# A change to a kernel

A Trainium2 kernel in raw Bass. Each change is traced through the code before it is run; then its result is given, and at the end why.

## The inputs

From the reference program:

~~~python
D_MODEL = 1024
BATCH = 1
SEQ = 256
DEPTH = 2
CHUNK = 64
Q_BLOCK = 128
HEAD_DIM = 64
FOX_HEADS = 8
FOX_DIM = FOX_HEADS * HEAD_DIM
GLA_HEADS = 4
GLA_DK = 64
GLA_DV = 128
GLA_QK = GLA_HEADS * GLA_DK
GLA_V = GLA_HEADS * GLA_DV
GLA_RANK = 16
GLA_TAU = 16.0
MIX_WIDTH = FOX_DIM + GLA_V
IN_COLS = 3 * FOX_DIM + FOX_HEADS + 2 * GLA_QK + 2 * GLA_V + GLA_RANK
S5_GROUP = 16
S5_GROUPS = D_MODEL // S5_GROUP
S5_STATE = 64
D_FF = 2816
N_EXPERTS = 8
TOP_K = 2
EXPERT_FF = 2816
N_EVEN = (DEPTH + 1) // 2
N_ODD = DEPTH // 2
EPS = 1e-6
N_MIXERS = 2
D_PLE = 256
RMS_EPS = 1e-6
SSD_EXPAND = 2
SSD_D_INNER = SSD_EXPAND * D_MODEL
SSD_HEAD_DIM = 64
SSD_HEADS = SSD_D_INNER // SSD_HEAD_DIM
SSD_GROUPS = 8
SSD_D_STATE = 128
SSD_CONV = 5
SSD_CHUNK = 128
SSD_BC = SSD_GROUPS * SSD_D_STATE
SSD_CONV_DIM = SSD_D_INNER + 4 * SSD_BC
SSD_IN_DIM = SSD_D_INNER + SSD_CONV_DIM + 2 * SSD_HEADS
GRID_W = 64
NA_HEAD_DIM = 64
NA_HEADS = D_MODEL // NA_HEAD_DIM
NA_WIN_ROWS = 8
def setup_inputs(seed=0):
    out = dict(first_inputs(seed))
    for name, value in second_inputs(seed + 1).items():
        if name != "x":
            out[name + "_2"] = value
    return out
def setup_inputs(seed=0):
    import zlib
    import numpy as np
    out = dict(_drawn_inputs(seed))
    spreads = {}
    factors = {'e_gla_b2': 8.0,
     'e_gla_norm': 3.807,
     'o_norm_mix': 6.099,
     'o_mod_mix_b': 3.305,
     'o_lam_re': 64.0,
     'o_log_dt': 2.887,
     'o_b_re': 3.283,
     'o_c_re': 2.778,
     'o_c_im': 3.23,
     'ffn1_norm_2': 4.876,
     'mix_norm_2': 2.843,
     'ffn2_norm_2': 7.508,
     'ple_norm_2': 58.613,
     'ple_post_norm_2': 44.857,
     'ssd_d_2': 64.0,
     'ssd_norm_2': 3.977,
     'na_q_norm_2': 28.363,
     'na_k_norm_2': 28.62,
     'na_rpb_2': 64.0,
     'ssd_conv_b_2': 5.815}
    for name, (base, spread) in spreads.items():
        noise = np.random.default_rng([zlib.crc32(name.encode()), seed]).standard_normal(out[name].shape)
        drawn = base * np.exp(spread * noise) if base else spread * noise
        out[name] = __import__('jax').numpy.asarray(drawn.astype(out[name].dtype))
    for name, factor in factors.items():
        out[name] = (out[name] * factor).astype(out[name].dtype)
    return out
~~~

## The kernel

This version passes the check below. Parts that the changes do not touch are left out, as marked.

~~~python
import math
from contextlib import ExitStack
import concourse.bass as bass
from concourse import mybir
F32 = mybir.dt.float32
F32R = mybir.dt.float32r
I32 = mybir.dt.int32
U32 = mybir.dt.uint32
ALU = mybir.AluOpType
ACT = mybir.ActivationFunctionType
P = 128
D = 1024
T = 256
FF = 2816
KD = D // P
KF = FF // P
COLS = 256
SETS = 3
GU_UNITS = FF // COLS
DN_UNITS = D // COLS
E_EXP = 8
# ... lines 22 to 28 stand in the diff
class Unit:
    def __init__(self, c, v=0):
        self.c, self.v, self.r = c, v, c % SETS
    def at(self, d):
        return self.v * SETS + (self.c + d)
    def full(self):
        return self.v * 16 + 16 * (self.c // SETS + 1)
class Tally:
    def __init__(self, sem):
        self.sem, self.n, self.v = sem, 0, 0
    def up(self, ins):
        ins.then_inc(self.sem, 1)
        self.n += 1
    def wait(self, eng):
        eng.wait_ge(self.sem, self.v + self.n)
def program(nc, A, out, stages=ORDER):
    base, n_units = {}, 0
    for name in stages:
        base[name] = n_units
        n_units += STAGE_UNITS[name]
    ctx = ExitStack()
    def sb(name, shape, dt=F32):
        return ctx.enter_context(nc.sbuf_tensor(name, shape, dt))
    def sb_both(name, shape):
        with nc.sbuf_tensor(name + "_r", shape, F32R) as rounded:
            pass
        return sb(name, shape), rounded
    def sem(name):
        return ctx.enter_context(nc.semaphore(name))
    ring, ring_r = sb_both("ring", [P, 2 * SETS, 11 * COLS])
    xT = sb("xT", [P, KD, T])
# ... lines 60 to 68 stand in the diff
    window = sb("window", [P, 64])
    parity = sb("parity", [P, 10])
    s5c = sb("s5c", [P, 4, 32])
# ... lines 72 to 81 left out
    ones = sb("ones", [P, T])
    mirror = sb("mirror", [P, P])
    halves = sb("halves", [P, P])
# ... lines 85 to 91 stand in the diff
    c_raw_cols = sb("c_raw_cols", [P, KD])
    csil = sb("csil", [P, KD])
    small = sb("small", [P, 128])
    banks = [ctx.enter_context(nc.psum_tensor(f"bank{i}", [P, 512], F32)) for i in range(8)]
    bank_sum, bank_x = banks[7], banks[6]
    slot_full = [sem(f"slot_full{i}") for i in range(2 * SETS)]
    unit_done = sem("unit_done")
    evac = sem("evac")
    silu_ready = sem("silu_ready")
    sq_ready, sum_ready, std_ready, h_ready = (sem(s) for s in ("sq_ready", "sum_ready", "std_ready", "h_ready"))
# ... lines 102 to 107 left out
    vec_tr = sem("vec_tr")
    vec_ready = sem("vec_ready")
# ... lines 110 to 116 stand in the diff
     b_zero, b_exp, c_exp, bc_tr, bc_cp) = (sem(n) for n in (
        "prm_in", "s5_dt", "s5_expo", "s5_mag", "s5_red", "s5_sin", "s5_rows", "s5_tr", "s5_cols", "range_ready",
        "sin_ready", "tab_ready", "raw_in", "b_zero", "b_exp", "c_exp", "bc_tr", "bc_cp"))
    bu_ready, bu_turned, turned, scanned, back_c, w_ready, w_used, y_ready, y_read, y_gelu, glu_sig = (
        sem(n) for n in ("bu_ready", "bu_turned", "turned", "scanned", "back_c", "w_ready", "w_used", "y_ready", "y_read",
                         "y_gelu", "glu_sig"))
# ... lines 123 to 133 left out
        sem(n) for n in ("rpb_in", "qk_raw", "qk_sq", "qk_sum", "qk_std", "qk_ready"))
# ... lines 135 to 143 left out
        sem(n) for n in ("gla_scores", "gla_masked", "gla_out", "gla_sq", "gla_sum", "gla_std", "gla_done"))
    score_ready, score_max, prob_exp, prob_ready, prob_tr, prob_cp, head_out, heads_read = (
        sem(n) for n in ("score_ready", "score_max", "prob_exp", "prob_ready", "prob_tr", "prob_cp", "head_out", "heads_read"))
    xg_low, hid_turned, hid_high, hid_low = (sem(n) for n in ("xg_low", "hid_turned", "hid_high", "hid_low"))
    w_high, w_low, h_high, h_low, act_high, act_low = (
        sem(n) for n in ("w_high", "w_low", "h_high", "h_low", "act_high", "act_low"))
    v_chain, a_chain, p_chain = sem("v_chain"), sem("a_chain"), sem("p_chain")
    def w3(name, *idx):
        a = A[name]
        for i in idx:
            a = a[i]
        return a.rearrange("(k p) m -> p k m", p=P)
# ... lines 156 to 198 left out
    def x_whole():
        head = {}
        at, now, nx, blocks = {}, (x_ready, 1), 1, KD - 2
        before = dict(even_in="em", even_ffn="ef", s5_in="om", moe="of", final="final", ffn1_0="ffn1_0", ssd_in="mix_0",
# ... lines 203 to 217 left out
    def slot(u, s, kk, rounded=False):
        return (ring_r if rounded else ring)[:, 2 * u.r + s, 0:kk * COLS].rearrange("p (k m) -> p k m", m=COLS)
    def repeat(eng, first, count, body, outer=0):
# ... lines 221 to 229 left out
    def area(first, n, width=T):
        return arena[:, first * T:(first + n) * T].rearrange("p (k t) -> p k t", t=width)
    has = lambda name: name in stages
# ... lines 233 to 236 left out
    DH = 64
    fox_q, fox_k, fox_v = area(0, 4), area(4, 4), area(8, 4, 2 * T)
    gla_q, gla_k, gla_v, gla_g = area(12, 2), area(14, 2), area(16, 4, 2 * T), area(20, 4)
    gla_b, gla_qd = area(24, 2), area(26, 2)
    gla_kd = area(28, 6)
    gla_a = area(34, 6, 3 * P)
    gla_o, gla_osq = area(40, 4), area(44, 4)
    gate_in, gate_low, soft = area(48, 3), area(51, 1), area(52, 3)
# ... lines 245 to 253 stand in the diff
            self.first, self.heads, self.q, self.k, self.v, self.out = first, heads, q, k, v, out
            self.widths, self.mask, self.bias = widths, mask, bias
        def part(self, h):
            return slice(DH * (h % 2), DH * (h % 2) + DH)
        def span(self, a):
            return slice(self.widths[0] * a, self.widths[0] * a + self.widths[a])
    FOX = Attention(0, 8, fox_q, fox_k, fox_v, lambda j: act[:, j, :], (P, T),
# ... lines 261 to 289 left out
    HIGH, LOW = slice(0, P), slice(P, T)
# ... lines 291 to 314 left out
    def gate_up_high(stage, u, s):
        last = (base[stage] + GU_UNITS - 1) % SETS
        return high_area((MOE_HIGH if stage == "moe" else 0) + 16 * ((u.r - last - 1) % SETS) + KD * s, KD)
    def down_high(i, s, stage=None):
        return high_area((MOE_HIGH if stage == "moe" else 0) + 24 * (i % 2) + 11 * s, 11)
    def slots_before(stage, i):
        if stage == "moe":
            return i * 2
        return (i + (SPLIT.index(stage) * STAGE_UNITS[stage] + (STAGE_UNITS["moe"] if has("moe") else 0))) * 2
    def next_unit(u):
# ... lines 325 to 334 stand in the diff
        def both(layer, u, i, *mod):
            early(*mod)
# ... lines 337 to 357 left out
    with nc.Block() as block:
        @block.sync
        def _(sp):
# ... lines 361 to 363 left out
            def load(u, s, src):
                kk, m = src.shape[1], src.shape[2]
                sp.dma_start(slot(u, s, kk)[:, :, 0:m], src).then_inc(slot_full[2 * u.r + s], 16)
# ... lines 367 to 378 left out
            def freed(u):
                if u.c >= SETS or not isinstance(u.v, int):
                    sp.wait_ge(unit_done, u.at(1 - SETS))
            def columns(stage, w, count=None, first=0):
                def body(u, i):
                    freed(u)
                    for s in range(2):
                        load(u, s, w[:, :, bass.ds(i * (2 * COLS) + s * COLS, COLS)])
                if stage == "mod_em":
                    for i in range(6):
                        if i == SETS:
                            small_loads()
                        body(Unit(i), i)
                    return
                repeat(sp, base[stage] + first, count or STAGE_UNITS[stage], body)
# ... lines 394 to 401 left out
            def even_ffn():
# ... lines 403 to 412 left out
            def ffn(stage, w_gate, w_up, w_down):
                def body(u, i):
                    freed(u)
                    for s, w in enumerate((w_gate, w_up)):
                        load(u, s, w[:, :, bass.ds(i * COLS, COLS)])
                repeat(sp, base[stage], GU_UNITS, body)
                rows_halved(base[stage] + GU_UNITS, w_down, DN_UNITS)
# ... lines 420 to 436 stand in the diff
                    even_ffn()
                if stage in ("s5_in", "s5_glu", "s5_out"):
                    columns(stage, w3(dict(s5_in="o_w_in", s5_glu="o_w_glu", s5_out="o_w_o")[stage], 0))
                if stage == "moe":
                    first = base[stage]
                    kinds = [A[n][0].rearrange("e (k p) m -> e p k m", p=P) for n in ("o_exp_gate", "o_exp_up", "o_exp_down")]
                    with sp.Fori(0, E_EXP) as e:
# ... lines 444 to 450 left out
                        for i in range(DN_UNITS):
                            u = Unit(first + GU_UNITS + i, e * 5)
                            freed(u)
                            sp.sem_inc(down_freed, 1)
# ... lines 455 to 482 left out
        def _(pool):
# ... lines 484 to 538 left out
            def s5_cosines():
                for c in range(NS // 4):
# ... lines 541 to 544 left out
                    nc.gpsimd.tensor_scalar(t, t, -2.0, 1.0, ALU.mult, ALU.add).then_inc(tab_ready, 1)
            def s5_main():
# ... lines 547 to 549 left out
                for i in range(NS + 1):
# ... lines 551 to 555 left out
                    if i >= 1:
# ... lines 557 to 563 left out
                        nc.gpsimd.tensor_tensor(u1[:, 1, :], u1[:, 1, :], u2[:, 0, :], ALU.add).then_inc(w_ready, 1)
            def ssd():
                for g in range(9):
# ... lines 567 to 572 left out
                    if g >= 1:
                        j = g - 1
# ... lines 575 to 600 stand in the diff
                    s5_cosines()
                if stage == "s5_in":
# ... lines 603 to 606 left out
        def _(pe):
# ... lines 608 to 624 left out
            def banks_free(u):
                if u.c >= SETS or not isinstance(u.v, int):
                    pe.wait_ge(evac, u.at(1 - SETS))
            def wide(u, kk, rhs, ready=None):
                banks_free(u)
                for s in range(2):
                    pe.wait_ge(slot_full[2 * u.r + s], u.full())
                    w = slot(u, s, kk)
                    for t in range(2):
                        for k in range(kk):
                            if ready and s == t == 0:
                                ready(k)
                            i = mm(banks[2 * u.r + s][:, t * T:(t + 1) * T], w[:, k, t * P:(t + 1) * P], rhs(k),
                                   start=(k == 0), stop=(k == kk - 1))
                i.then_inc(unit_done, 1)
            def tokens_first(u, kk, lhs, width=COLS):
                banks_free(u)
                for s in range(2):
                    pe.wait_ge(slot_full[2 * u.r + s], u.full())
                    for a in range(2):
                        for k in range(kk):
                            i = mm(banks[2 * u.r + s][:, a * COLS:(a + 1) * COLS], lhs(k, a), slot(u, s, kk)[:, k, :],
                                   start=(k == 0), stop=(k == kk - 1))
                i.then_inc(unit_done, 1)
            def deep(u, kk, rhs, ready=None):
# ... lines 650 to 659 left out
                i.then_inc(unit_done, 1)
            def norm(name):
# ... lines 662 to 666 left out
                i.then_inc(sum_ready, 1)
# ... lines 668 to 672 left out
            def mod_sums(u, parts, bank):
                for s in range(2):
                    for t in range(2):
                        i = mm(bank[:, 2 * s + t:2 * s + t + 1], parts[:, s, t * P:(t + 1) * P], ones[:, 0:1],
                               start=True, stop=True)
                i.then_inc(unit_done, 1)
            def mod_em():
                pe.wait_ge(x_ready, 1)
                for i in range(6):
                    u = Unit(base["mod_em"] + i)
                    banks_free(u)
# ... lines 684 to 700 stand in the diff
                mod_in_ffn(pe, first, lambda u, i: wide(u, KD, h, ready if u.c == first else None), modulation,
                           lambda u, i: deep(u, KF, lambda k: act[:, k, :], hidden if i == 0 else None))
            def ffn(stage, name):
# ... lines 704 to 717 left out
                def gate_up(u, i):
# ... lines 719 to 729 left out
                    ins.then_inc(unit_done, 1)
# ... lines 731 to 735 left out
                def down(i):
# ... lines 737 to 747 left out
                    ins.then_inc(unit_done, 1)
# ... lines 749 to 752 left out
            def attention(at, banks_ready):
# ... lines 754 to 764 left out
                def turn(h):
                    g = at.first + h
                    pe.wait_ge(prob_ready, g + 1)
                    if h >= 2:
                        pe.wait_ge(prob_cp, g - 1)
                    bank = banks[2 + h % 2]
                    for a in range(2):
# ... lines 772 to 778 stand in the diff
                    g = at.first + h
                    pe.wait_ge(prob_cp, g + 1)
                    if h >= 4 and h % 2 == 0:
                        pe.wait_ge(heads_read, g // 2 - 1)
                    bank = banks[4 + (h // 2) % 2]
                    late = P if at.widths[0] == P else 0
                    mm(bank[at.part(h), 0:T], at.v[:, 0, h * DH:(h + 1) * DH], probsT[:, h % 2, 0:T], start=True, stop=False)
# ... lines 786 to 800 stand in the diff
                ready = h_of("em")
                u = Unit(first)
                banks_free(u)
                for s, n in ((0, 8), (1, 16)):
                    pe.wait_ge(slot_full[2 * u.r + s], u.full())
                    for k in range(KD):
                        if s == 0:
                            ready(k)
# ... lines 809 to 826 stand in the diff
                    kd = gla_kd[:, 2 * (i % 3):2 * (i % 3) + 2, :]
                    for hd in range(4):
                        part = slice(DH * (hd % 2), DH * (hd % 2) + DH)
                        q = gla_qd[part, hd // 2, i * GB:(i + 1) * GB]
                        for s in range(2 if i >= NB // 2 else 1):
                            col = i * GB if s == 0 else T + i * GB - P
# ... lines 833 to 845 left out
                attention(FOX, lambda: pe.wait_ge(gla_done, 1))
                pe.wait_ge(heads_read, n_fox // 2)
            def s5_prep():
# ... lines 849 to 852 left out
            def s5_in():
# ... lines 854 to 1174 left out
        def _(se):
# ... lines 1176 to 1202 left out
            def even_ffn():
# ... lines 1204 to 1208 left out
            def ffn(stage, name):
# ... lines 1210 to 1213 left out
                def down(i):
                    u = Unit(first + GU_UNITS + i)
                    se.wait_ge(unit_done, u.at(-1))
                    for s in range(2):
                        high_part(u, s, 11, down_high(i, s))
                def hidden(u, i):
                    se.wait_ge(evac, u.at(1))
                    pair = act[:, 2 * i:2 * i + 2, :] if isinstance(i, int) else act[:, bass.ds(i * 2, 2), :]
                    high = act_hi[:, 2 * i:2 * i + 2, :] if isinstance(i, int) else act_hi[:, bass.ds(i * 2, 2), :]
                    activation(high, pair, ACT.Copy).then_inc(act_high, 1)
                def step(u, i):
                    if u.c == first + GU_UNITS - 1:
                        down(0)
                    else:
                        se.wait_ge(unit_done, u.at(2 - SETS))
# ... lines 1229 to 1233 left out
                for k in range(KD):
                    se.wait_ge(h_ready, KD * H_BEFORE[name] + k + 1)
                    activation(h_hi[:, k, :], hT[:, k, :], ACT.Copy).then_inc(h_high, 1)
# ... lines 1237 to 1241 left out
            def silu(u):
                se.wait_ge(unit_done, u.at(1))
# ... lines 1244 to 1266 stand in the diff
                tally.up(activation(x[1], x[1], ACT.Exp, scale=-1.0))
                tally.wait(se)
                activation(x[1], x[1], ACT.Ln, bias=ones[0:p, 0:1]).then_inc(soft_ready, 1)
            def attention(at):
                def exps(h):
# ... lines 1272 to 1278 stand in the diff
                    g = at.first + h
                    se.wait_ge(prob_tr, g + 1)
                    if h >= 2:
                        se.wait_ge(head_out, g - 1)
                    n = sum(at.widths)
                    activation(probsT[:, h % 2, 0:n], banks[2 + h % 2][:, 0:n], ACT.Copy).then_inc(prob_cp, 1)
# ... lines 1285 to 1297 stand in the diff
                se.wait_ge(cols_in, 16 * (len(COL_LOADS) + 3))
                u = Unit(base[st])
                se.wait_ge(unit_done, u.at(1))
                activation(gate_in[0:8, 2, :], banks[2 * u.r][0:8, 0:T], ACT.Identity, bias=small[0:8, FB_COL:FB_COL + 1])\
                    .then_inc(gate_x, 1)
# ... lines 1303 to 1322 stand in the diff
                    se.wait_ge(key_raw, i + 1)
                    w = P if i < NB // 2 else T
                    kd = gla_kd[:, 2 * (i % 3):2 * (i % 3) + 2, 0:w]
# ... lines 1326 to 1333 stand in the diff
                    se.wait_ge(gla_out, 2 * j + 2)
                    activation(flat(gla_osq[:, 2 * j:2 * j + 2, :]), banks[4 + j][:, :], ACT.Square).then_inc(gla_sq, 1)
# ... lines 1336 to 1340 left out
            def s5_prep():
                se.wait_ge(prm_in, 48)
                activation(prm(3, 2), prm(2, 2), ACT.Exp).then_inc(s5_dt, 1)
                se.wait_ge(s5_expo, 1)
                activation(prm(6), prm(7), ACT.Exp).then_inc(s5_mag, 1)
                se.wait_ge(s5_red, 1)
                activation(prm(8), prm(5), ACT.Sin)
                activation(prm(9), prm(5), ACT.Sin, scale=0.5).then_inc(s5_sin, 1)
            def s5_tables():
                for c in range(NS // 4):
# ... lines 1351 to 1354 left out
                    activation(r, r, ACT.Sin, scale=0.5).then_inc(sin_ready, 1)
            def s5_in():
# ... lines 1357 to 1374 left out
            def s5_glu():
# ... lines 1376 to 1381 left out
            def moe():
# ... lines 1383 to 1440 left out
                def hidden_high(u, i, e):
                    se.wait_ge(hid_turned, e * GU_UNITS + (i + 1))
                    dst = act_r[:, 2 * i:2 * i + 2, HIGH] if isinstance(i, int) else act_r[:, bass.ds(i * 2, 2), HIGH]
# ... lines 1444 to 1496 left out
            def na():
# ... lines 1498 to 1506 left out
                for c in range(4):
                    u = Unit(first + c)
                    dst = (na_q, na_k)[c // 2]
# ... lines 1510 to 1564 left out
        def _(ve):
# ... lines 1566 to 1592 left out
            def mod_products(u, parts, before):
                for s in range(2):
                    ve.wait_ge(slot_full[2 * u.r + s], u.full())
                for k in range(KD):
                    for s in range(2):
                        w, c = slot(u, s, KD)[:, k, :], csil[:, k:k + 1]
                        if k == 0:
                            ins = nc.vector.tensor_scalar(parts[:, s, :], w, c, None, ALU.mult)
                        else:
                            ve.wait_ge(mod_dve, before + (2 * (k - 1) + s + 1))
# ... lines 1603 to 1608 stand in the diff
                dst, bias = ((mods[:, m, col:col + 4], vc[:, 2, 24 * m + col:24 * m + col + 4]) if isinstance(i, int) else
                             (mods[:, m, bass.ds(col, 4)], vc[:, 2, bass.ds(col + 24 * m, 4)]))
# ... lines 1611 to 1617 stand in the diff
                ve.wait_ge(csil_ready, 1)
# ... lines 1619 to 1629 left out
            def even_ffn():
                norm("ef")
                first = base["even_ffn"]
                def gate_up(u, i):
                    ve.wait_ge(silu_ready, i + (silus[0] + 1))
# ... lines 1635 to 1641 stand in the diff
                    ve.wait_ge(unit_done, u.at(1))
                    add_to_x(u, i, lambda k: mods[:, 1, 16 + k:17 + k])
# ... lines 1644 to 1647 left out
            def add_to_x(u, i, gate):
                x = xT[:, 2 * i:2 * i + 2, :].rearrange("p k t -> p (k t)")
                if not callable(gate):
                    nc.vector.scalar_tensor_tensor(out=x, in0=banks[u.r * 2][:, :], scalar=gate, in1=x,
                                                   op0=ALU.mult, op1=ALU.add).then_inc(evac, 1)
# ... lines 1653 to 1657 left out
                ins.then_inc(evac, 1)
            def gate_times_up(u, i):
                nc.vector.tensor_tensor(act[:, bass.ds(i * 2, 2), :].rearrange("p k t -> p (k t)"), silu_g[:, u.r, :],
                                        banks[2 * u.r + 1][:, :], ALU.mult).then_inc(evac, 1)
            def low_part(u, s, kk, high, before):
                ve.wait_ge(w_high, before + (s + 1))
                nc.vector.tensor_tensor(slot(u, s, kk, rounded=True), slot(u, s, kk), as_f(high), ALU.subtract).then_inc(w_low, 1)
            def ffn(stage, name, gate):
# ... lines 1666 to 1696 left out
                for i in range(DN_UNITS):
# ... lines 1698 to 1700 left out
                    ve.wait_ge(unit_done, u.at(1))
                    add_to_x(u, i, gate)
            def like(t, mask):
                return t.rearrange("p (b c) -> p b c", c=64) if len(mask.shape) == 3 else t
            def attention(at):
# ... lines 1706 to 1716 stand in the diff
                    nc.vector.tensor_scalar(row_max[:, h % 2, :], row_max[:, h % 2, :], -1.0, None, ALU.mult).then_inc(score_max, 1)
                def divide(h):
                    ve.wait_ge(prob_exp, at.first + h + 1)
# ... lines 1720 to 1726 stand in the diff
                    if step < at.heads:
# ... lines 1728 to 1738 stand in the diff
                tally.wait(ve)
# ... lines 1740 to 1745 stand in the diff
                tally.wait(ve)
# ... lines 1747 to 1752 left out
                for j in range(2):
                    b = gla_b[:, j, :].rearrange("p (n t) -> p n t", t=GB)
                    tally.up(nc.vector.tensor_tensor(gla_qd[:, j, :].rearrange("p (n t) -> p n t", t=GB), b,
# ... lines 1756 to 1761 stand in the diff
                    w = P if i < NB // 2 else T
# ... lines 1763 to 1767 left out
                def key(i):
# ... lines 1769 to 1771 left out
                    nc.vector.tensor_tensor(kd, kd, gla_k[:, :, 0:w], ALU.mult).then_inc(key_ready, 1)
                for i in range(3):
                    raw(i)
# ... lines 1775 to 1780 stand in the diff
                        raw(i + 3)
# ... lines 1782 to 1793 left out
                nc.vector.tensor_tensor(act[:, 4:8, :], gla_o[:, :, :], gla_g[:, :, :], ALU.mult).then_inc(gla_done, 1)
                attention(FOX)
            def s5_prep():
# ... lines 1797 to 1841 left out
            def s5_in():
# ... lines 1843 to 1898 left out
            def s5_glu():
# ... lines 1900 to 2108 left out
            def na():
# ... lines 2110 to 2112 left out
                for c in range(4):
# ... lines 2114 to 2119 left out
                    nc.vector.scalar_tensor_tensor(out=t, in0=t, scalar=gain, in1=rs[:, :], op0=ALU.mult, op1=ALU.mult).then_inc(qk_ready, 1)
                attention(NA)
            def out_product(stage, gate):
                for i in range(STAGE_UNITS[stage]):
                    u = Unit(base[stage] + i)
                    ve.wait_ge(unit_done, u.at(1))
# ... lines 2126 to 2131 left out
                    ins.then_inc(evac, 1)
            def ple(stage):
# ... lines 2134 to 2145 left out
                nc.vector.tensor_tensor(xT[:, :, :], xT[:, :, :], act[:, 8:16, :], ALU.add).then_inc(x_ready, 1)
            for stage in stages:
# ... lines 2148 to 2154 stand in the diff
                if stage == "even_out":
                    out_product(stage, lambda m: mods[:, 0, 16 + m:17 + m])
# ... lines 2157 to 2170 left out
                if stage == "ssd_out":
                    for i in range(4):
                        u = Unit(base[stage] + i)
                        ve.wait_ge(unit_done, u.at(1))
# ... lines 2175 to 2207 left out
~~~

## The check

Each version is built for the chip and then run in the instruction-level simulator with its race detector on. The run must end, and the outputs must be finite and agree with the reference within bounds. A version can fail by a data race, a semaphore race, a deadlock, NaN or inf, wrong values, a read of memory that it has not written, or a refusal by the build. The simulator fills memory that was never written with NaN and refuses most reads of bytes that still belong to an earlier tile.

## Change 1, to the kernel above

~~~diff
--- before.py
+++ after.py
@@ -22,7 +22,7 @@
 EPS = 1e-6
 NEG = -1e30
 STAGE_UNITS = dict(
-    mod_em=6, even_in=7, mod_ef=6, s5_prep=0, even_out=2, even_ffn=15 + 12, s5_tab=0, s5_in=2, s5_glu=2, s5_out=2,
+    mod_em=6, even_in=13, mod_ef=0, s5_prep=0, even_out=2, even_ffn=15 + 12, s5_tab=0, s5_in=2, s5_glu=2, s5_out=2,
     moe=15 * E_EXP, final=0, ffn1_0=15, ssd_in=17, ssd_out=4, ffn2_0=15, ple_0=4, ffn1_1=15, na_in=6, na_out=2,
     ffn2_1=15, ple_1=4)
 ORDER = list(STAGE_UNITS)
@@ -60,9 +60,9 @@
     hT, hT_r = sb_both("hT", [P, KD, T])
     sq, sq_r = sb_both("sq", [P, KD, T])
     act, act_r = sb_both("act", [P, KF, T])
-    store_area, store_area_r = sb_both("store_area", [P, 72 * T])
-    arena = store_area[:, 0:64 * T]
-    ptmp, rs = store_area[:, 64 * T:68 * T], store_area[:, 68 * T:72 * T]
+    store_area, store_area_r = sb_both("store_area", [P, 85 * T])
+    arena = store_area[:, 0:77 * T]
+    rs, ptmp = store_area[:, 77 * T:81 * T], store_area[:, 81 * T:85 * T]
     silu_g = sb("silu_g", [P, SETS, 2 * T])
     gla_w2 = sb("gla_w2", [16, T])
     ramp = sb("ramp", [P, T])
@@ -85,7 +85,7 @@
     causal = sb("causal", [P, 3, P])
     upper = sb("upper", [P, 3, P])
     lower = sb("lower", [P, 3, P])
-    vrows = sb("vrows", [P, 5, P])
+    vrows = store_area[:, 72 * T:72 * T + 5 * P].rearrange("p (t q) -> p t q", q=P)
     vc = sb("vc", [P, 5, P])
     mods = sb("mods", [P, 4, 24])
     gains = sb("gains", [P, 4, KD])
@@ -110,7 +110,6 @@
     csil_ready = sem("csil_ready")
     mod_ready = sem("mod_ready")
     mod_dve = sem("mod_dve")
-    mod_pool = sem("mod_pool")
     out_tr, out_cp, out_done = sem("out_tr"), sem("out_cp"), sem("out_done")
     cols_in = sem("cols_in")
     (prm_in, s5_dt, s5_expo, s5_mag, s5_red, s5_sin, s5_rows, s5_tr, s5_cols, range_ready, sin_ready, tab_ready, raw_in,
@@ -245,9 +244,11 @@
     fox_cum = area(55, 1)
     EVEN = [(1536, 8, 3080, 16), (1544, COLS, 1800, COLS), (2056, COLS, 2312, COLS), (0, COLS, 256, COLS),
             (512, COLS, 768, COLS), (1024, COLS, 1280, COLS), (2568, COLS, 2824, COLS)]
+    MIX_AT, EF_AT = (0, 1, 3, 5, 7, 9, 11), (2, 4, 6, 8, 10, 12)
     GB = 32
     NB = T // GB
-    probs, probsT = area(56, 4, 2 * T), area(60, 4, 2 * T)
+    PROBS = 4
+    probs, probsT = area(64, 8, 2 * T), area(60, 4, 2 * T)
     p_tok, pT = act[:, 16:18, :], act[:, 18:20, :]
     class Attention:
         def __init__(self, first, heads, q, k, v, out, widths, mask, bias):
@@ -325,10 +326,7 @@
         return Unit(u.c + 1, u.v)
     MOD_STEPS = 2 * KD
     em_parts = lambda i: area(2 * i, 2)
-    ef_parts = lambda i: sq[:, 2 * (i % 4):2 * (i % 4) + 2, :]
     ffn_mod_parts = lambda i: sq[:, 2 * i:2 * i + 2, :]
-    EF_AT = {1: 0, 2: 1, 3: 2, 6: 3, 7: 4, 8: 5}
-    ef_bank = lambda i: (bank_x, bank_sum)[i % 2]
     def mod_weights(name):
         return A[name][0].rearrange("(p k) m -> p k m", p=P)
     def mod_in_ffn(eng, first, gate_up, modulation, down, early=lambda *a: None):
@@ -420,17 +418,24 @@
             def ffn2(stage, name, i):
                 gu = w3(f"{name}_w_gu_2", i)
                 ffn(stage, gu[:, :, 0:FF], gu[:, :, FF:2 * FF], w3(f"{name}_w_down_2", i))
-            MODW = dict(mod_em="e_mod_mix_w", mod_ef="e_mod_ffn_w")
-            for stage in stages:
-                if stage in MODW:
-                    columns(stage, mod_weights(MODW[stage]))
-                if stage == "even_in":
-                    w = w3("e_w_in", 0)
-                    for i, (c0, n0, c1, n1) in enumerate(EVEN):
-                        u = Unit(base[stage] + i)
-                        freed(u)
+            def even_in():
+                w, mod = w3("e_w_in", 0), mod_weights("e_mod_ffn_w")
+                for at in range(STAGE_UNITS["even_in"]):
+                    u = Unit(base["even_in"] + at)
+                    freed(u)
+                    if at in MIX_AT:
+                        c0, n0, c1, n1 = EVEN[MIX_AT.index(at)]
                         load(u, 0, w[:, :, c0:c0 + n0])
                         load(u, 1, w[:, :, c1:c1 + n1])
+                    else:
+                        col = EF_AT.index(at) * 2 * COLS
+                        for s in range(2):
+                            load(u, s, mod[:, :, col + s * COLS:col + (s + 1) * COLS])
+            for stage in stages:
+                if stage == "mod_em":
+                    columns(stage, mod_weights("e_mod_mix_w"))
+                if stage == "even_in":
+                    even_in()
                 if stage == "even_out":
                     columns(stage, w3("e_w_o", 0))
                 if stage == "even_ffn":
@@ -575,26 +580,7 @@
                         pool.wait_ge(pair_read, 2 * j + 2)
                         y = arena[:, 2 * j * T:(2 * j + 2) * T].rearrange("p (k t) -> p k t", t=T)
                         nc.gpsimd.tensor_tensor(y, y, act[:, 2 * j:2 * j + 2, :], ALU.mult).then_inc(y_gated, 1)
-            def mod_ef():
-                for i in range(6):
-                    u = Unit(base["mod_ef"] + i)
-                    if i == 0:
-                        pool.wait_ge(sum_ready, 1)
-                    if i >= 4:
-                        pool.wait_ge(unit_done, base["mod_ef"] + i - 3)
-                    for s in range(2):
-                        w = slot(u, s, KD)
-                        pool.wait_ge(slot_full[2 * u.r + s], u.full())
-                        tally.up(nc.gpsimd.tensor_tensor(w, w, csil[:, :].rearrange("p (k m) -> p k m", m=1).to_broadcast([P, KD, COLS]),
-                                                         ALU.mult))
-                        for n in (4, 2):
-                            tally.wait(pool)
-                            tally.up(nc.gpsimd.tensor_tensor(w[:, 0:n, :], w[:, 0:n, :], w[:, n:2 * n, :], ALU.add))
-                        tally.wait(pool)
-                        nc.gpsimd.tensor_tensor(ef_parts(i)[:, s, :], w[:, 0, :], w[:, 1, :], ALU.add).then_inc(mod_pool, 1)
             for stage in stages:
-                if stage == "mod_ef":
-                    mod_ef()
                 if stage == "s5_prep":
                     s5_angles()
                 if stage == "s5_tab":
@@ -684,17 +670,21 @@
                     pe.wait_ge(mod_dve, MOD_STEPS * (i + 1))
                     mod_sums(u, em_parts(i), banks[2 * u.r])
             def mod_ef(i):
-                u = Unit(base["mod_ef"] + i)
-                pe.wait_ge(mod_pool, 2 * (i + 1))
-                pe.wait_ge(evac, base["mod_ef"] + max(i - 1, 0))
-                mod_sums(u, ef_parts(i), ef_bank(i))
+                u = Unit(base["even_in"] + EF_AT[i])
+                pe.wait_ge(mod_dve, 6 * MOD_STEPS + KD * (i + 1))
+                w = ring[:, 2 * u.r:2 * u.r + 2, 0:COLS]
+                for s in range(2):
+                    for t in range(2):
+                        col = 4 * i + 2 * s + t
+                        ins = mm(bank_sum[:, col:col + 1], w[:, s, t * P:(t + 1) * P], ones[:, 0:1], start=True, stop=True)
+                ins.then_inc(unit_done, 1)
             def even_ffn():
                 norm("ef")
                 first = base["even_ffn"]
                 ready = h_of("ef")
                 def modulation(u, which, i, place):
                     banks_free(u)
-                    pe.wait_ge(mod_dve, (i + (6 * which + 7)) * MOD_STEPS)
+                    pe.wait_ge(mod_dve, (i + (6 * which + 7)) * MOD_STEPS + 6 * KD)
                     mod_sums(u, ffn_mod_parts(place), banks[2 * u.r])
                 def hidden(k):
                     pe.wait_ge(evac, first + max(k // 2 * 2, 1))
@@ -772,7 +762,7 @@
                         for b in range(at.widths[a] // P):
                             col = b * T + a * P - (P if b == 1 and at.widths[0] == P else 0)
                             i = nc.tensor.transpose(bank[:, col:col + P],
-                                                    probs[:, h % 2, at.widths[0] * a + b * P:at.widths[0] * a + (b + 1) * P],
+                                                    probs[:, h % PROBS, at.widths[0] * a + b * P:at.widths[0] * a + (b + 1) * P],
                                                     ident[:, :])
                     i.then_inc(prob_tr, 1)
                 def outputs(h):
@@ -786,15 +776,13 @@
                     mm(bank[at.part(h), late:T], at.v[:, 1, h * DH:(h + 1) * DH], probsT[:, h % 2, T:2 * T - late],
                        start=False, stop=True).then_inc(head_out, 1)
                 banks_ready()
-                for step in range(at.heads + 2):
+                for step in range(at.heads + 3):
                     if step < at.heads:
                         scores(step)
-                    if 0 <= step - 1 < at.heads:
-                        turn(step - 1)
-                    if step >= 2:
-                        outputs(step - 2)
-                    if at is FOX and has("mod_ef") and step in EF_AT:
-                        mod_ef(EF_AT[step])
+                    if 0 <= step - 2 < at.heads:
+                        turn(step - 2)
+                    if step >= 3:
+                        outputs(step - 3)
             def even_mixer():
                 norm("em")
                 first = base["even_in"]
@@ -809,18 +797,24 @@
                         i = mm(banks[2 * u.r + s][0:n, 0:T], slot(u, s, KD)[:, k, 0:n], h(k), start=(k == 0), stop=(k == KD - 1))
                 i.then_inc(unit_done, 1)
                 by_token = lambda k, a: hT[:, k, a * P:(a + 1) * P]
-                wide(Unit(first + 1), KD, h)
-                tokens_first(Unit(first + 2), KD, by_token)
+                wide(Unit(first + MIX_AT[1]), KD, h)
+                mod_ef(0)
+                tokens_first(Unit(first + MIX_AT[2]), KD, by_token)
                 pe.wait_ge(evac, first + 1)
                 pe.wait_ge(cols_in, 16 * (len(COL_LOADS) + 3))
                 for j in range(2):
                     i = mm(bank_x[:, j * T:(j + 1) * T], gla_w2[:, j * P:(j + 1) * P], soft[0:16, 2, :], start=True, stop=True)
                 i.then_inc(decay_ps, 1)
-                wide(Unit(first + 3), KD, h)
-                wide(Unit(first + 4), KD, h)
-                tokens_first(Unit(first + 5), KD, by_token)
-                wide(Unit(first + 6), KD, h)
-                pe.wait_ge(evac, first + 7)
+                mod_ef(1)
+                wide(Unit(first + MIX_AT[3]), KD, h)
+                mod_ef(2)
+                wide(Unit(first + MIX_AT[4]), KD, h)
+                mod_ef(3)
+                tokens_first(Unit(first + MIX_AT[5]), KD, by_token)
+                mod_ef(4)
+                wide(Unit(first + MIX_AT[6]), KD, h)
+                mod_ef(5)
+                pe.wait_ge(evac, first + MIX_AT[6] + 1)
                 pe.wait_ge(query_ready, 1)
                 for i in range(NB):
                     pe.wait_ge(key_ready, i + 1)
@@ -1244,23 +1238,23 @@
                 if u.c >= SETS or not isinstance(u.v, int):
                     se.wait_ge(evac, u.at(1 - SETS))
                 activation(silu_g[:, u.r, :], banks[2 * u.r][:, :], ACT.Silu).then_inc(silu_ready, 1)
-            def store(stage, i, dst, func=ACT.Copy, scale=1.0):
+            def store(stage, i, dst, func=ACT.Copy, scale=1.0, with_ef=0):
                 u = Unit(base[stage] + i)
                 se.wait_ge(unit_done, u.at(1))
                 for s in range(2):
                     ins = activation(dst(s), banks[2 * u.r + s][:, :], func, scale=scale)
-                ins.then_inc(evac, 1)
+                ins.then_inc(evac, 1 + with_ef)
             def flat(t):
                 return t.rearrange("p k t -> p (k t)")
             def by_half(v, s):
                 return v[:, :, s * COLS:(s + 1) * COLS]
-            def store_tokens(stage, i, v, col0=0):
+            def store_tokens(stage, i, v, col0=0, with_ef=0):
                 u = Unit(base[stage] + i)
                 se.wait_ge(unit_done, u.at(1))
                 for s in range(2):
                     ins = activation(v[:, :, col0 + s * COLS:col0 + (s + 1) * COLS],
                                      banks[2 * u.r + s][:, :].rearrange("p (a m) -> p a m", a=2), ACT.Copy)
-                ins.then_inc(evac, 1)
+                ins.then_inc(evac, 1 + with_ef)
             def softplus_of_minus_abs(x, p):
                 tally.up(activation(x[1], x[0], ACT.Abs))
                 tally.wait(se)
@@ -1272,7 +1266,7 @@
                     g = at.first + h
                     se.wait_ge(score_max, g + 1)
                     for a in range(2):
-                        ins = activation(probs[:, h % 2, at.span(a)], probs[:, h % 2, at.span(a)], ACT.Exp,
+                        ins = activation(probs[:, h % PROBS, at.span(a)], probs[:, h % PROBS, at.span(a)], ACT.Exp,
                                          bias=row_max[:, h % 2, a:a + 1], accum_out=row_sum[:, h % 2, a:a + 1])
                     ins.then_inc(prob_exp, 1)
                 def copy(h):
@@ -1285,13 +1279,13 @@
                 def read(j):
                     se.wait_ge(head_out, at.first + 2 * j + 2)
                     activation(at.out(j), banks[4 + j % 2][:, 0:T], ACT.Copy).then_inc(heads_read, 1)
-                for step in range(at.heads + 3):
+                for step in range(at.heads + 4):
                     if step < at.heads:
                         exps(step)
-                    if 0 <= step - 1 < at.heads:
-                        copy(step - 1)
-                    if step >= 4 and step % 2 == 0:
-                        read(step // 2 - 2)
+                    if 0 <= step - 2 < at.heads:
+                        copy(step - 2)
+                    if step >= 5 and step % 2 == 1:
+                        read((step - 5) // 2)
             def even_mixer():
                 norm("em")
                 st = "even_in"
@@ -1303,20 +1297,20 @@
                 activation(soft[0:16, 2, :], banks[2 * u.r + 1][0:16, 0:T], ACT.Copy).then_inc(evac, 1)
                 se.wait_ge(gate_x, 1)
                 softplus_of_minus_abs((gate_in[0:8, 2, :], gate_low[0:8, 0, :]), 8)
-                store(st, 1, lambda s: flat(gla_q if s == 0 else gla_k))
-                store_tokens(st, 2, gla_v)
+                store(st, MIX_AT[1], lambda s: flat(gla_q if s == 0 else gla_k), with_ef=1)
+                store_tokens(st, MIX_AT[2], gla_v, with_ef=1)
                 se.wait_ge(decay_ps, 1)
                 for j in range(2):
                     tally.up(activation(gate_in[:, j, :], bank_x[:, j * T:(j + 1) * T], ACT.Identity, bias=vcol("e_gla_b2", j)))
                 tally.wait(se)
-                se.wait_ge(evac, base[st] + 3)
+                se.wait_ge(evac, base[st] + MIX_AT[2] + 1)
                 nc.scalar.activation(soft[:, 0:2, :], gate_in[:, 0:2, :], ACT.Abs).then_inc(decay_x, 1)
                 se.wait_ge(decay_x, 1)
                 tally.up(activation(soft[:, 0:2, :], soft[:, 0:2, :], ACT.Exp, scale=-1.0))
                 tally.wait(se)
                 activation(soft[:, 0:2, :], soft[:, 0:2, :], ACT.Ln, bias=ones[:, 0:1]).then_inc(soft_ready, 1)
-                store(st, 3, lambda s: flat(fox_q[:, 2 * s:2 * s + 2, :]), scale=DH ** -0.5)
-                store(st, 4, lambda s: flat(fox_k[:, 2 * s:2 * s + 2, :]))
+                store(st, MIX_AT[3], lambda s: flat(fox_q[:, 2 * s:2 * s + 2, :]), scale=DH ** -0.5, with_ef=1)
+                store(st, MIX_AT[4], lambda s: flat(fox_k[:, 2 * s:2 * s + 2, :]), with_ef=1)
                 se.wait_ge(query_raw, 1)
                 activation(gla_qd[:, :, :], gla_qd[:, :, :], ACT.Exp, scale=1.0 / 16.0).then_inc(query_exp, 1)
                 def key(i):
@@ -1326,8 +1320,8 @@
                     activation(kd, kd, ACT.Exp, scale=-1.0 / 16.0).then_inc(key_exp, 1)
                 for i in range(3):
                     key(i)
-                store_tokens(st, 5, fox_v)
-                store(st, 6, lambda s: flat(gla_g[:, 2 * s:2 * s + 2, :]), ACT.Silu)
+                store_tokens(st, MIX_AT[5], fox_v, with_ef=1)
+                store(st, MIX_AT[6], lambda s: flat(gla_g[:, 2 * s:2 * s + 2, :]), ACT.Silu, with_ef=1)
                 for i in range(3, NB):
                     key(i)
                 for j in range(2):
@@ -1603,6 +1597,15 @@
                             ins = nc.vector.scalar_tensor_tensor(out=parts[:, s, :], in0=w, scalar=c, in1=parts[:, s, :],
                                                                  op0=ALU.mult, op1=ALU.add)
                         ins.then_inc(mod_dve, 1)
+            def products_in_place(u, before):
+                for s in range(2):
+                    ve.wait_ge(slot_full[2 * u.r + s], u.full())
+                w = lambda k: ring[:, 2 * u.r:2 * u.r + 2, k * COLS:(k + 1) * COLS]
+                nc.vector.tensor_scalar(w(0), w(0), csil[:, 0:1], None, ALU.mult).then_inc(mod_dve, 1)
+                for k in range(1, KD):
+                    ve.wait_ge(mod_dve, before + k)
+                    nc.vector.scalar_tensor_tensor(out=w(0), in0=w(k), scalar=csil[:, k:k + 1], in1=w(0),
+                                                   op0=ALU.mult, op1=ALU.add).then_inc(mod_dve, 1)
             def mod_out(u, m, i, bank):
                 ve.wait_ge(unit_done, u.at(1))
                 col = i * 4
@@ -1611,7 +1614,8 @@
                 nc.vector.tensor_tensor(dst, bank[:, 0:4], bias, ALU.add).then_inc(evac, 1)
             def mod_gain(m, last):
                 name = ("e_norm_mix", "e_norm_ffn", "o_norm_mix", "o_norm_ffn")[m]
-                ve.wait_ge(evac, last + 1)
+                if last is not None:
+                    ve.wait_ge(evac, last + 1)
                 nc.vector.scalar_tensor_tensor(out=gains[:, m, :], in0=mods[:, m, KD:2 * KD], scalar=1.0,
                                                in1=vcol(name, 0, KD), op0=ALU.add, op1=ALU.mult).then_inc(mod_ready, 1)
             def mod_em():
@@ -1635,7 +1639,7 @@
                     gate_times_up(u, i)
                 def products(u, which, i, place):
                     ve.wait_ge(unit_done, u.at(1 - 2 * SETS))
-                    mod_products(u, ffn_mod_parts(place), (i + (6 * which + 6)) * MOD_STEPS)
+                    mod_products(u, ffn_mod_parts(place), (i + (6 * which + 6)) * MOD_STEPS + 6 * KD)
                 def modulation(u, which, i, place):
                     mod_out(u, 2 + which, i, banks[2 * u.r])
                 def down(u, i):
@@ -1706,11 +1710,11 @@
                 def maxima(h):
                     g = at.first + h
                     ve.wait_ge(score_ready, g + 1)
-                    if h >= 2:
-                        ve.wait_ge(prob_tr, g - 1)
+                    if h >= PROBS:
+                        ve.wait_ge(prob_tr, g - PROBS + 1)
                     for a in range(2):
                         tally.up(nc.vector.tensor_tensor_reduce(
-                            out=like(probs[:, h % 2, at.span(a)], at.mask(h, a)), in0=like(banks[h % 2][:, at.span(a)], at.mask(h, a)),
+                            out=like(probs[:, h % PROBS, at.span(a)], at.mask(h, a)), in0=like(banks[h % 2][:, at.span(a)], at.mask(h, a)),
                             in1=at.mask(h, a), scale=1.0,
                             scalar=-3e38, op0=ALU.add, op1=ALU.max, accum_out=row_max[:, h % 2, a:a + 1]))
                     tally.wait(ve)
@@ -1720,7 +1724,7 @@
                     tally.up(nc.vector.reciprocal(row_inv[:, h % 2, :], row_sum[:, h % 2, :]))
                     tally.wait(ve)
                     for a in range(2):
-                        ins = nc.vector.tensor_scalar(probs[:, h % 2, at.span(a)], probs[:, h % 2, at.span(a)],
+                        ins = nc.vector.tensor_scalar(probs[:, h % PROBS, at.span(a)], probs[:, h % PROBS, at.span(a)],
                                                       row_inv[:, h % 2, a:a + 1], None, ALU.mult)
                     ins.then_inc(prob_ready, 1)
                 for step in range(at.heads + 1):
@@ -1728,11 +1732,11 @@
                         maxima(step)
                     if step >= 1:
                         divide(step - 1)
-                    if at is FOX and has("mod_ef") and step in EF_AT:
-                        i = EF_AT[step]
-                        mod_out(Unit(base["mod_ef"] + i), 1, i, ef_bank(i))
             def even_mixer():
                 norm("em")
+                def products(i):
+                    products_in_place(Unit(base["even_in"] + EF_AT[i]), 6 * MOD_STEPS + KD * i)
+                products(0)
                 ve.wait_ge(soft_ready, 1)
                 x = gate_in[0:8, 2, :]
                 tally.up(nc.vector.tensor_scalar(x, x, 0.0, None, ALU.min))
@@ -1740,6 +1744,7 @@
                 tally.up(nc.vector.tensor_tensor(x, x, gate_low[0:8, 0, :], ALU.subtract))
                 tally.wait(ve)
                 tally.up(nc.vector.tensor_tensor_scan(fox_cum[0:8, 0, :], ones[0:8, :], x, 0.0, ALU.mult, ALU.subtract))
+                products(1)
                 ve.wait_ge(soft_ready, 2)
                 x = gate_in[:, 0:2, :]
                 tally.up(nc.vector.tensor_scalar(x, x, 0.0, None, ALU.min))
@@ -1756,6 +1761,8 @@
                                                      b[:, :, GB // 2 - 1:GB // 2].to_broadcast([P, NB, GB]), ALU.subtract))
                 tally.wait(ve)
                 nc.vector.tensor_scalar(gla_qd[:, :, :], gla_qd[:, :, :], -FLOOR, None, ALU.min).then_inc(query_raw, 1)
+                products(2)
+                products(3)
                 def raw(i):
                     if i >= 3:
                         ve.wait_ge(key_used, i - 2)
@@ -1775,6 +1782,11 @@
                 ve.wait_ge(query_exp, 1)
                 nc.vector.scalar_tensor_tensor(out=gla_qd[:, :, :], in0=gla_qd[:, :, :], scalar=DH ** -0.5, in1=gla_q[:, :, :],
                                                op0=ALU.mult, op1=ALU.mult).then_inc(query_ready, 1)
+                products(4)
+                products(5)
+                ve.wait_ge(unit_done, base["even_in"] + STAGE_UNITS["even_in"])
+                tally.up(nc.vector.tensor_tensor(mods[:, 1, :], bank_sum[:, 0:24], vc[:, 2, 24:48], ALU.add))
+                tally.wait(ve)
                 for i in range(NB):
                     key(i)
                     if i + 3 < NB:
@@ -2148,7 +2160,7 @@
                 if stage == "mod_em":
                     mod_em()
                 if stage == "mod_ef":
-                    mod_gain(1, base["mod_ef"] + 5)
+                    mod_gain(1, None)
                 if stage == "even_in":
                     ve.wait_ge(mod_ready, 1)
                     even_mixer()
~~~

### Trace

1. Hunks in order.
- `STAGE_UNITS`: even_in 7 to 13, mod_ef 6 to 0.
- `store_area` 72T to 85T. `arena` 64T to 77T. `rs` and `ptmp` move to 77T and 81T.
- `vrows` loses its own tensor and becomes a view at 72T.
- `mod_pool` goes.
- `MIX_AT`, `EF_AT` and `PROBS` appear. `probs` becomes four slots at area 64 to 72.
- The `ef_parts` and `ef_bank` helpers go.
- SP interleaves the loads of the two weights.
- Pool loses `mod_ef`.
- PE `mod_ef` reads `ring` and writes `bank_sum` columns 0 to 23. The `mod_dve` offset grows by 6*KD.
- Attention on PE and ScalarE runs one step later.
- `store` and `store_tokens` can raise `evac` by 2.
- VectorE gains `products_in_place`, a 24-column bias add, and `mod_gain(1, None)`.

2. Unit numbers. The base of even_in is 6. Old 6+7+6 and new 6+13+0 both put even_out at 19. PE raises `unit_done` in this order: unit 6 to 7, `wide` to 8, `mod_ef(0)` to 9, then 10, 11 and so on to 19 at `mod_ef(5)`. That is one raise per unit in index order, so `freed`, which waits for c-2, still names the slot's previous user.

3. Does `evac` stay in step? The soft copy makes 7, and the six stores by 2 make 9, 11, 13, 15, 17, 19. For unit 9, `banks_free` asks 7; its banks 0 and 1 were last used by unit 6. Unit 13 asks 11; its earlier bank user is unit 7, evacuated at 9. Unit 17 asks 15, and unit 11 was evacuated at 13. The ScalarE wait `base[st] + MIX_AT[2] + 1` is 10 and passes at 11. The PE wait for 18 passes at 19. The skipped values harm no wait. The skill's statement that compute semaphores step by 1 is not worded as a refusal of 2.

4. Are the in-place products ordered? `products(0)` waits for both `slot_full` semaphores of unit 8, value 48, the third load of r=2. Step k waits `before + k` with before 96, so each read of `w(0)` follows the previous write. PE waits 96+8 and then reads `w[:, s, ...]`. SP refills only after `unit_done` 9. The last trip has before 136, PE waits 144, and even_ffn starts at 96+48 = 144. The chain is closed by `pe.wait_ge(mod_dve, 6 * MOD_STEPS + KD * (i + 1))`. Both SBUF tensor inputs start at partition 0, so the quadrant warning does not apply.

5. Can the interleave deadlock? `products(1)` follows `soft_ready` 1, which needs only unit 6. `products(2)` and `products(3)` follow `soft_ready` 2, which needs unit 9 and the decay matmul, both issued by PE before `mod_ef(1)`. `products(3)` needs unit 14's load, hence `unit_done` 12, which is unit 11; that unit needs `evac` 9. `products(4)` follows `query_exp`, which follows ScalarE's store of unit 13 (`unit_done` 14, after `mod_ef(2)`). `products(5)` needs `unit_done` 16, which is unit 15, and that needs `evac` 13. VectorE's wait for 19 needs unit 17 with `evac` 15. No cycle appears.

6. Does anything else touch `bank_sum` between the sums? `norm("em")` is over once PE has waited on `h_ready` in the first unit. The add reads 24 columns at `unit_done` 19, and `tally.wait(ve)` precedes `key(0)`, so PE's GLA work behind `key_ready` comes later. Each column is one matmul with start and stop; by the skill's PSUM rules `first_mm` clears bits and not data, so earlier columns survive. `mod_gain(1, None)` reads `mods` after that same `tally.wait`.

7. Attention. `maxima(h)` writes slot h%4 after `prob_tr` g-3, the transpose of head h-4. `row_max` has two slots, yet `divide(h-2)` has already waited for that head's exponent before `maxima(h)`. `row_sum` is rewritten by `exps(h)` only after `score_max` h+1, behind the tallied reciprocal of `divide(h-2)`. For eight heads ScalarE reads at steps 5, 7, 9 and 11, j 0 to 3; PE's `outputs(4)` at step 7 needs `heads_read` 1, given at step 5. For sixteen heads the last read is step 19, j 7, inside `range(20)`. The lag agrees on the three engines.

8. Removed waits. The Pool code, its `mod_pool` increments and PE's wait on them leave together. The uses of `ef_bank` and `ef_parts` in printed lines are all gone.

9. Moved buffers. Probs at 64T to 72T, `vrows` at 72T to 74.5T and `rs` from 77T do not overlap. `em_parts` ends at 12T. The lines that load and transpose `vrows`, and the body of `high_area`, are left out.

10. Space, in bytes per partition, since every printed tensor can be added. `ring` 6 x 2816 x 4 = 67584. `xT`, `hT` and `sq` 24576, sum 92160. `act` 22528, sum 114688. `store_area` 85 x 1024 = 87040, sum 201728. `silu_g` 6144, sum 207872. `gla_w2` and `ramp` 2048, sum 209920. `window`, `parity` and `s5c` 808, sum 210728. `ones`, `mirror` and `halves` 2048, sum 212776. The three masks 4608, sum 217384. `vc` 2560, sum 219944. `mods`, `gains`, the two condition columns and `small` 1088, sum 221032. The rounded twins add nothing: `sb_both` closes them before the real tensor is opened. Lines 72 to 81 are left out and can only add.

11. Against which limit? The Trainium skill's SBUF size table gives 224 KiB active less a 16 KiB descriptor scratch, about 208 KiB, or 212992 bytes. The earlier version's printed tensors are 221032 - 13312 + 2560 = 210280, which fits under it with 2712 to spare. The new printed sum is above it by 8040 before the unseen tensors. Only if that scratch is not reserved here does the full 229376 apply, and then 8344 bytes remain for the unseen lines.

12. Weighing. The semaphore counts, the slot reuse and the attention lag all close. The one open fault is the growth of `store_area` to 85T, partly repaid by `vrows`, which exceeds the stated usable space and would be met at build time, before any run. The doubt is whether the scratch is reserved for this kernel. The forecast is a refusal by the build for lack of SBUF. Should the build accept it, a pass is expected; the riskiest new access would then be PE's read of `ring`, closed by the wait quoted in step 4.

Verdict before the run: the build refuses it (chance of passing: 42 in 100).

### Result

The version passed the check. It also gave the right result on a Trainium2 chip.

## Why change 1 passed

A near version failed with a semaphore race:

~~~text
SemaphoreRace: Activation (I-10718) increments semaphore 107:evac from 10 to 11 and is not ordered after PE (I-1739)'s wait for it >= 9, which can be met by Activation (I-10713) (incremented it to 8) and also by this update: on hardware the wait may pass after either.
~~~

From that version to this one (the hunks that bear on the fault; 2 others are left out):

~~~diff
--- before.py
+++ after.py
@@ -1239,15 +1239,15 @@
                     se.wait_ge(evac, u.at(1 - SETS))
                 activation(silu_g[:, u.r, :], banks[2 * u.r][:, :], ACT.Silu).then_inc(silu_ready, 1)
-            def store(stage, i, dst, func=ACT.Copy, scale=1.0):
+            def store(stage, i, dst, func=ACT.Copy, scale=1.0, with_ef=0):
                 u = Unit(base[stage] + i)
                 se.wait_ge(unit_done, u.at(1))
                 for s in range(2):
                     ins = activation(dst(s), banks[2 * u.r + s][:, :], func, scale=scale)
-                ins.then_inc(evac, 1)
+                ins.then_inc(evac, 1 + with_ef)
             def flat(t):
                 return t.rearrange("p k t -> p (k t)")
             def by_half(v, s):
                 return v[:, :, s * COLS:(s + 1) * COLS]
-            def store_tokens(stage, i, v, col0=0):
+            def store_tokens(stage, i, v, col0=0, with_ef=0):
                 u = Unit(base[stage] + i)
                 se.wait_ge(unit_done, u.at(1))
@@ -1255,5 +1255,5 @@
                     ins = activation(v[:, :, col0 + s * COLS:col0 + (s + 1) * COLS],
                                      banks[2 * u.r + s][:, :].rearrange("p (a m) -> p a m", a=2), ACT.Copy)
-                ins.then_inc(evac, 1)
+                ins.then_inc(evac, 1 + with_ef)
             def softplus_of_minus_abs(x, p):
                 tally.up(activation(x[1], x[0], ACT.Abs))
@@ -1298,8 +1298,6 @@
                 se.wait_ge(gate_x, 1)
                 softplus_of_minus_abs((gate_in[0:8, 2, :], gate_low[0:8, 0, :]), 8)
-                store(st, MIX_AT[1], lambda s: flat(gla_q if s == 0 else gla_k))
-                se.sem_inc(evac, 1)
-                store_tokens(st, MIX_AT[2], gla_v)
-                se.sem_inc(evac, 1)
+                store(st, MIX_AT[1], lambda s: flat(gla_q if s == 0 else gla_k), with_ef=1)
+                store_tokens(st, MIX_AT[2], gla_v, with_ef=1)
                 se.wait_ge(decay_ps, 1)
                 for j in range(2):
~~~

The easiest place to break was `evac`: six even_in units have no evacuation, yet every wait counts units. `ins.then_inc(evac, 1 + with_ef)` keeps the count by raising it by 2 on completion of the second copy: 7, 9, 11, up to 19. PE's wait for 9 (unit 11, `u.at(1 - SETS)`) is then met by one update, the store of unit 7.

The near version split it: a store raised by 1, then `se.sem_inc(evac, 1)`. The message has Activation I-10718 taking `evac` from 10 to 11, unordered after PE I-1739's wait for 9. I-10713, which made 8, could also meet that wait. I-10718 is likely the `se.sem_inc` after `store_tokens(st, MIX_AT[2], ...)`, and I-10713 the store of unit 7 or its companion; the message names no lines.

The deciding rule follows from the message: an increment that a wait did not count, but that could stand in for one it counted, must be ordered after the wait or after the increments that the wait counted. The Trainium skill's PSUM page gives the mechanism: a sequencer instruction waits for earlier work to be dispatched, not completed, so such an increment can run ahead of the store. Of unit 11's banks 4 and 5, the printed lines show only bank 4 used shortly before, by the sums of unit 5 into `banks[2 * u.r]`, since unit 8 sums into `bank_sum`; harm from this pair on a chip was not run.

The trace in hindsight. Step 11 went wrong. It took "about 208 KiB, or 212992 bytes" as the limit, though step 12 admitted doubt whether the scratch is reserved here. The sum of 221032 recounts correctly and the kernel built, so that limit did not bind. The skill's size table gives it only with the scratch reserved, and this build left the kernel more than that. The fault that step 12 forecasts falls with it. Step 11's own alternative, 229376 with 8344 left, is compatible with the build. The earlier kernel's 210280 already left only 2712 bytes under the smaller limit, with `ident`, `row_max`, `row_sum` and `row_inv` not in the sum: a warning that the smaller limit was doubtful, though not proof.

Step 3 checked `evac` values and named the stores that supply them, but did not ask whether the extra count rides on the completing copy. It skipped unit 11, whose wait for 9 is the one in the message. What closes it was printed: the increment of 2 rides on the last copy. Its remark on steps of 1 let the matter go on wording; the skill's overview says compute semaphores increment by 1, and this run, on the chip too, accepted 2.

To carry over. When a unit-counted semaphore must skip units, check that the extra count rides on the completing engine instruction and not on a separate sequencer increment that nothing orders after it, and check that each increment a wait does not count, but that could stand in for one it counts, is ordered after the wait or after the increments that it counts.
